# A change to a kernel

A Trainium2 kernel in raw Bass. Each change is traced through the code before it is run; then its result is given, and at the end why.

## The inputs

From the reference program:

~~~python
D_MODEL = 1024
BATCH = 1
SEQ = 512
DEPTH = 2
D_MIX = D_MODEL
HEAD_DIM = 64
H_FOX = 6
FOX_W = H_FOX * HEAD_DIM
CONV_GROUPS = 4
CONV_W = CONV_GROUPS * HEAD_DIM
CONV_K = 3
H_MLA = 6
Q_LORA = 256
KV_LORA = 256
QK_NOPE = 64
QK_ROPE = 32
V_DIM = 64
MLA_W = H_MLA * V_DIM
N_OUT_HEADS = D_MIX // HEAD_DIM
IN_W = 3 * FOX_W + H_FOX + 3 * CONV_W + Q_LORA + KV_LORA + QK_ROPE
ROPE_THETA = 10000.0
Q_BLOCK = 128
D_FF = 2816
N_EXPERTS = 8
TOP_K = 2
D_EXPERT = 3584
MOE_BLOCK = 128
N_DENSE = (DEPTH + 1) // 2
N_MOE = DEPTH // 2
ALPHA = (2 * DEPTH) ** 0.25
BETA = (8 * DEPTH) ** -0.25
LN_EPS = 1e-5
RMS_EPS = 1e-6
kernel_name = 'hybrid_fox_conv_mla_deepnorm_moe'
_drawn_inputs = setup_inputs
def setup_inputs(seed: int = 0) -> dict:
    key = jax.random.key(seed)
    ks = jax.random.split(key, 24)
    def nrm(k, shape, scale):
        return jax.random.normal(k, shape, jnp.float32) * scale
    return {
        'x': nrm(ks[0], (BATCH, SEQ, D_MODEL), 1.0),
        'c': nrm(ks[1], (BATCH, D_MODEL), 1.0),
        'w_mod': nrm(ks[2], (DEPTH, D_MODEL, 6 * D_MODEL), 0.3 * D_MODEL ** -0.5),
        'b_mod': nrm(ks[3], (DEPTH, 6 * D_MODEL), 0.02),
        'w_in': nrm(ks[4], (DEPTH, D_MODEL, IN_W), D_MODEL ** -0.5),
        'b_fgate': jnp.linspace(1.0, 5.0, H_FOX, dtype=jnp.float32)[None, :] + nrm(ks[5], (DEPTH, H_FOX), 0.1),
        'w_conv': nrm(ks[6], (DEPTH, CONV_K, CONV_W), CONV_K ** -0.5),
        'q_norm_g': 1.0 + nrm(ks[7], (DEPTH, Q_LORA), 0.02),
        'kv_norm_g': 1.0 + nrm(ks[8], (DEPTH, KV_LORA), 0.02),
        'w_uq': nrm(ks[9], (DEPTH, Q_LORA, H_MLA * (QK_NOPE + QK_ROPE)), Q_LORA ** -0.5),
        'w_ukv': nrm(ks[10], (DEPTH, KV_LORA, H_MLA * (QK_NOPE + V_DIM)), KV_LORA ** -0.5),
        'head_norm_g': 1.0 + nrm(ks[11], (DEPTH, D_MIX), 0.02),
        'w_o': nrm(ks[12], (DEPTH, D_MIX, D_MODEL), BETA * D_MIX ** -0.5),
        'ln1_g': 1.0 + nrm(ks[13], (DEPTH, D_MODEL), 0.02),
        'ln1_b': nrm(ks[14], (DEPTH, D_MODEL), 0.02),
        'ln2_g': 1.0 + nrm(ks[15], (DEPTH, D_MODEL), 0.02),
        'ln2_b': nrm(ks[16], (DEPTH, D_MODEL), 0.02),
        'ffn_w_gate': nrm(ks[17], (N_DENSE, D_MODEL, D_FF), D_MODEL ** -0.5),
        'ffn_w_up': nrm(ks[18], (N_DENSE, D_MODEL, D_FF), D_MODEL ** -0.5),
        'ffn_w_down': nrm(ks[19], (N_DENSE, D_FF, D_MODEL), BETA * D_FF ** -0.5),
        'router_w': nrm(ks[20], (N_MOE, D_MODEL, N_EXPERTS), D_MODEL ** -0.5),
        'exp_w_gate': nrm(ks[21], (N_MOE, N_EXPERTS, D_MODEL, D_EXPERT), D_MODEL ** -0.5),
        'exp_w_up': nrm(ks[22], (N_MOE, N_EXPERTS, D_MODEL, D_EXPERT), D_MODEL ** -0.5),
        'exp_w_down': nrm(ks[23], (N_MOE, N_EXPERTS, D_EXPERT, D_MODEL), BETA * D_EXPERT ** -0.5),
    }
def setup_inputs(seed=0):
    import zlib
    import numpy as np
    out = dict(_drawn_inputs(seed))
    spreads = {}
    factors = {'q_norm_g': 8.0, 'kv_norm_g': 5.372, 'head_norm_g': 4.138}
    for name, (base, spread) in spreads.items():
        noise = np.random.default_rng([zlib.crc32(name.encode()), seed]).standard_normal(out[name].shape)
        drawn = base * np.exp(spread * noise) if base else spread * noise
        out[name] = jnp.asarray(drawn.astype(out[name].dtype))
    for name, factor in factors.items():
        out[name] = (out[name] * factor).astype(out[name].dtype)
    return out
~~~

## The kernel

This version passes the check below. Parts that the changes do not touch are left out, as marked.

~~~python
import concourse.bass as bass
from concourse import mybir
from contextlib import ExitStack
P = 128
T, D = 512, 1024
TC, DC = T // P, D // P
NL = 2
HEADS, HD = 6, 64
KQ_MLA = 96
ROPE = 32
IN_W = 2470
FF, FE, NE = 2816, 3584, 8
# ... lines 13 to 18 left out
C_ID, C_ONE, C_TRI, C_STRI, C_MASK, C_COS, C_SIN, C_IOTA, C_REV, C_ROW, C_EPS = (
    0, 128, 256, 384, 512, 640, 704, 768, 1280, 1288, 1296)
C_W = 1300
RING = 6
# ... lines 23 to 30 left out
def program(nc, a, out, ybuf):
    fp32, f32r, i32, u32 = mybir.dt.float32, mybir.dt.float32r, mybir.dt.int32, mybir.dt.uint32
    ACT, ALU, AX = mybir.ActivationFunctionType, mybir.AluOpType, mybir.AxisListType
    ds = bass.ds
    MUL, ADD, SUB, MAX, MIN = ALU.mult, ALU.add, ALU.subtract, ALU.max, ALU.min
    ctx = ExitStack()
    with ctx:
        start = (nc.sbuf_base + 31) // 32 * 32
        used = [start]
        def at(name, shape, dt, offset=None):
            size = 4
            for n in shape[1:]:
                size *= n
            if offset is None:
                offset = used[0]
                used[0] += (size + 31) // 32 * 32
            return nc.alloc_sbuf_tensor_at(name, shape, dt, offset=offset)
        sems = {}
        def sem(name):
            if name not in sems:
                sems[name] = ctx.enter_context(nc.semaphore(name))
            return sems[name]
        X = at("X", [P, TC, D], fp32)
        XL = at("XL", [P, TC, D], f32r, start)
        HTH = at("HTH", [P, DC, T], f32r)
        hth_at = start + 16384
        HTL = at("HTL", [P, DC, T], f32r)
        htl_at = hth_at + 16384
        RAW = [at(f"RAW{i}", [P, UNIT], fp32) for i in range(RING)]
        WH = [at(f"WH{i}", [P, UNIT], f32r) for i in range(RING)]
# ... lines 61 to 67 stand in the diff
        CACT = at("CACT", [P, DC], fp32)
# ... lines 69 to 78 stand in the diff
        BNS = at("BNS", [P, 2, 12], fp32)
        MV = at("MV", [P, 2, 2], fp32)
        LNS = at("LNS", [P, 2, 2], fp32)
        RW = at("RW", [P, DC, NE], fp32)
        RWH = at("RWH", [P, DC, NE], f32r)
# ... lines 84 to 89 stand in the diff
        arena = used[0]
        QA = at("QA", [P, HEADS, TC, KQ_MLA], fp32)
        KA = at("KA", [P, HEADS, TC, KQ_MLA], fp32)
        VA = at("VA", [P, HEADS, TC, HD], fp32)
        zr_at = used[0]
        ZR = at("ZR", [P, TC, ZW], fp32)
        oa_at = used[0]
        OA = at("OA", [P, TC, 16, HD], fp32)
        assert used[0] <= nc.sbuf_usable_end, (used[0], nc.sbuf_usable_end)
        MACC = [at(f"MACC{i}", [P, D], fp32, oa_at + 4096 * i) for i in range(2)]
        MODW = [at(f"MODW{i}", [P, D], fp32, oa_at + 4096 * (2 + i)) for i in range(2)]
# ... lines 101 to 103 left out
        QT = [at(f"QT{i}", [P, T], fp32, hth_at + 8192 + 2048 * i) for i in range(2)]
        KT = [at(f"KT{i}", [P, T], fp32, hth_at + 12288 + 2048 * i) for i in range(2)]
        SQ = [at(f"SQ{i}", [P, TC, KQ_MLA], fp32, zr_at + 3072 * i) for i in range(2)]
        SK = [at(f"SK{i}", [P, TC, KQ_MLA], fp32, zr_at + 3072 * i + 1536) for i in range(2)]
        PR = [at(f"PR{i}", [P, T], fp32, zr_at + 6144 + 2048 * i) for i in range(2)]
        PTS = [at(f"PTS{i}", [P, T], fp32, zr_at + 10240 + 2048 * i) for i in range(2)]
        RTMP = at("RTMP", [P, 4, HEADS * TC * 16], fp32, zr_at + 14336)
        WCV = at("WCV", [P, 3, 256], fp32, oa_at + 8192)
        OSQ = at("OSQ", [P, TC, D], fp32, arena)
        ACC = at("ACC", [P, DC, T], fp32, arena)
        HAH = at("HAH", [P, 2, T], f32r, arena + 16384)
        HAL = at("HAL", [P, 2, T], f32r, arena + 20480)
# ... lines 116 to 122 stand in the diff
        assert arena + 45056 + 16384 <= nc.sbuf_usable_end
        PS = ctx.enter_context(nc.psum_tensor("PS", [P, 8, 512], fp32))
        w_in = a["w_in"].rearrange("l (k p) n -> l p k n", p=P)
        w_mod = a["w_mod"].rearrange("l (k p) n -> l p k n", p=P)
# ... lines 127 to 137 left out
        def load(eng, c, d6, src, k, n):
            if c >= RING:
                eng.wait_ge(split, c - RING + 1 + RING * d6)
            dst = RAW[c % RING][:, 0:k * n].rearrange("p (k n) -> p k n", k=k)
            eng.dma_start(dst, src).then_inc(raw_ready[c % RING], 16)
        def round_unit(eng, c, d6, n=UNIT):
# ... lines 144 to 148 left out
        def rest_unit(eng, c, d6, n=UNIT):
            s = c % RING
            eng.wait_ge(rounded, c + 1 + RING * d6)
            eng.tensor_tensor(WL[s][:, 0:n], RAW[s][:, 0:n], WH[s][:, 0:n].bitcast(fp32), SUB).then_inc(split, 1)
# ... lines 153 to 159 left out
        te_t, te_a, te_h, te_l = sem("te_transposed"), sem("te_scaled"), sem("te_rounded"), sem("te_split")
        TE = {}
        for l in range(NL):
            for j, (stage, _) in enumerate([("h1", 8), ("c", 4), ("o", 8), ("h2", 8)]):
                TE[stage, l] = 28 * l + [0, 8, 12, 20][j]
        TE_X = 28 * NL
        def te_scale(eng, m, md, bank, n, scale, bias=0.0):
            eng.wait_ge(te_t, m + 1 + md)
            if m >= 2:
                eng.wait_ge(te_l, m - 1 + md)
            eng.activation(TMP[:, m % 2, 0:n], PS[:, bank, 0:n], ACT.Identity, bias=bias, scale=scale).then_inc(te_a, 1)
        def te_split(eng, m, md, k, n):
            eng.wait_ge(te_a, m + 1 + md)
            eng.tensor_copy(HTH[:, k, 0:n], TMP[:, m % 2, 0:n]).then_inc(te_h, 1)
            eng.wait_ge(te_h, m + 1 + md)
            eng.tensor_tensor(HTL[:, k, 0:n], TMP[:, m % 2, 0:n], HTH[:, k, 0:n].bitcast(fp32), SUB).then_inc(te_l, 1)
        def te_transposes(eng, m, bank, srcs):
# ... lines 177 to 182 stand in the diff
        MOD_WHEN = {(0, 0): [2], (0, 1): [3], (0, 2): [4], (0, 3): [5], (0, 4): [6, 7],
                    (1, 0): [8], (1, 1): [9], (1, 2): [10], (1, 3): [11], (1, 4): []}
        def mod_bank(c, j):
            return ((c + 1) % 2) * 4 + (2 if c < 4 else j * 2)
        def mod_load(eng, q):
# ... lines 188 to 192 left out
            eng.dma_start(MACC[q % 2][0:1, :], a["b_mod"][l:l + 1, s * D:(s + 1) * D]).then_inc(macc_init, 16)
            for k in range(DC):
# ... lines 195 to 197 left out
                eng.dma_start(MODW[m % 2][:, :], w_mod[l, :, k, s * D:(s + 1) * D]).then_inc(modw_ready[m % 2], 16)
        def mod_sum(eng, q):
            eng.wait_ge(macc_init, 16 * (q + 1))
            for k in range(DC):
# ... lines 202 to 205 left out
                eng.scalar_tensor_tensor(out=MACC[q % 2][:, :], in0=MODW[m % 2][:, :], scalar=CACT[:, k:k + 1],
                                         in1=MACC[q % 2][:, :], op0=MUL, op1=ADD).then_inc(modw_used, 1)
# ... lines 208 to 227 left out
        def shift_col(l, j, k):
            return MODC[:, 4 * l + 2 * j, k:k + 1]
        def scale_col(l, j, k):
            return MODC[:, 4 * l + 2 * j + 1, k:k + 1]
# ... lines 232 to 240 left out
        osq, on_sum, on_sqrt, on_rd, on_done = (sem("on_" + s) for s in ("sq", "sum", "sqrt", "rd", "done"))
        ln_v, ln_s, ln_n, ln_x, lnr_load = (sem("ln_" + s) for s in ("var", "sqrt", "norm", "x", "rows"))
# ... lines 243 to 247 left out
        def stage_head(eng, hb, h, p, K, wait):
# ... lines 249 to 251 left out
            eng.tensor_copy(SK[p][:, :, 0:K], KA[:, ds(h, 1), :, 0:K]).then_inc(A["staged"], 1)
        def att_tq(eng, hb, p, K, first=False):
# ... lines 254 to 264 left out
        def att_score(eng, hb, i, p, K, first=False):
# ... lines 266 to 271 left out
        def att_tp(eng, hb, i, wait=True):
# ... lines 273 to 287 left out
        def att_pe(eng, l, g):
# ... lines 289 to 309 left out
            if g == 0:
                eng.wait_ge(gate_q, 2 * (l + 1))
                eng.wait_ge(te_l, TE["c", l] + 4)
# ... lines 313 to 323 left out
        def att_act(eng, l, g):
            K, b = (HD + 2, KQ_MLA)[g], ATT(l, g)
            def qev(hb, p):
                eng.wait_ge(A["tq"], hb + 1)
                eng.copy(QT[p][0:K, :], PS[0:K, 6, :]).then_inc(A["qev"], 1)
# ... lines 329 to 335 left out
            def pev(hb, i, wait=True):
# ... lines 337 to 340 left out
                eng.copy(PTS[i % 2][:, 0:n], PS[:, 4 + i % 2, 0:n]).then_inc(A["pev"], 1)
# ... lines 342 to 361 left out
        def att_dve(eng, l, g):
# ... lines 363 to 366 left out
            def soft(hb, i, p):
                eng.wait_ge(A["score"], 4 * hb + i + 1)
                diag = PS[:, i, i * P:(i + 1) * P]
                eng.tensor_tensor(diag, diag, CST[:, C_MASK:C_MASK + P], ADD).then_inc(A["mask"], 1)
# ... lines 371 to 409 left out
        def ln_dve(eng, n, src, ready, dst_last=None):
            def tail(i):
# ... lines 412 to 417 left out
                eng.tensor_tensor(X[:, i, :], X[:, i, :], LNR[:, 1, :], ADD).then_inc(ln_x, 1)
            for i in range(TC):
# ... lines 420 to 427 left out
                eng.scalar_tensor_tensor(out=X[:, i, :], in0=X[:, i, :], scalar=ALPHA, in1=t[:, :],
                                         op0=MUL, op1=ADD).then_inc(ln_bn, 1)
# ... lines 430 to 445 left out
        def ln_act(eng, n):
            for i in range(TC):
                m = 4 * n + i
                eng.wait_ge(ln_bn, 5 * m + 5)
                eng.activation(LNS[:, i % 2, 0:1], MV[:, i % 2, 1:2], ACT.Sqrt, bias=CST[:, C_EPS:C_EPS + 1]).then_inc(ln_s, 1)
                eng.wait_ge(ln_v, m + 1)
                eng.activation(X[:, i, :], X[:, i, :], ACT.Identity, bias=LNS[:, i % 2, 1:2],
                               scale=LNS[:, i % 2, 0:1]).then_inc(ln_n, 1)
        def ln_rows(eng, n):
# ... lines 455 to 459 left out
            else:
                eng.wait_ge(y_st, CLEARED + 16 * NE)
            for j, name in enumerate((f"ln{w + 1}_g", f"ln{w + 1}_b")):
                eng.dma_start(LNR[:, j, :], a[name][l:l + 1, :].to_broadcast([P, D])).then_inc(lnr_load, 16)
        silu_done, hm_done, hh_done, hl_done = (sem(s) for s in ("silu", "h_product", "h_rounded", "h_split"))
# ... lines 465 to 471 stand in the diff
            def unit(s, g, j):
                return s.base + 4 + j, s.G * s.e + g - 1
            def unit0(s, j):
                return s.base + j, s.G * s.e
            def last(s, j):
                return s.base + 4 + j, s.G * s.e + s.G - 1
# ... lines 478 to 484 stand in the diff
                for w in range(2):
                    for half in range(2):
                        c, d = units(2 * w + half)
                        if half == 0 and not first:
                            eng.wait_ge(hm_done if w else silu_done, sw.gb + g)
                        eng.wait_ge(split, used_at((c, d)))
                        s = c % RING
                        for fc in range(2):
                            for kk in range(4):
                                k, o = 4 * half + kk, kk * 256 + fc * P
                                for j, (wt, xt) in enumerate(((WH, xh), (WL, xh), (WH, xl))):
                                    ins = eng.matmul(PS[:, 2 * w + fc, 0:N], wt[s][:, o:o + P], xt[:, k, 0:N],
                                                     start=(k == 0 and j == 0), stop=(k == DC - 1 and j == 2))
                        ins.then_inc(unit_used, 1)
            def down(g, units):
                (c0, d0), (c1, d1) = units(4), units(5)
                eng.wait_ge(hl_done, sw.gb + g + 1)
                eng.wait_ge(split, used_at((c1, d1)))
                for dc in range(DC):
                    if small:
                        o = PS[:, 4 + dc // 2, dc % 2 * 256:dc % 2 * 256 + N]
                    else:
                        eng.wait_ge(dtaken, DC * (sw.gb + g) + DC + dc - 3)
# ... lines 508 to 520 left out
                else:
                    ins.then_inc(dpart, 1)
                    eng.wait_ge(dpart, DC * (sw.gb + g + 1))
                    eng.sem_inc(unit_used, 1)
            if small:
                for b in range(4):
                    ins = eng.matmul(PS[:, 4 + b, :], ZERO[:, 0:P], ZERO[:, :], start=True, stop=False,
                                     skip_group_check=True)
                ins.then_inc(dpart, DC * sw.G)
            gate_up(0, sw.unit0, True)
# ... lines 531 to 538 stand in the diff
            def body(g, first):
                for j in range(2):
                    round_unit(eng, *sw.unit(g, j))
                silu0(g - 1, first)
                for j in range(2, 4):
                    round_unit(eng, *sw.unit(g, j))
                if not first:
                    eng.wait_ge(unit_used, used_at(sw.unit(g - 1, 5)))
                rounded_h(g - 1)
                for j in range(4, 6):
                    round_unit(eng, *sw.unit(g, j))
            def silu0(g, first):
                if first:
                    eng.wait_ge(unit_used, used_at(sw.unit0(1)))
                else:
                    eng.wait_ge(hl_done, sw.gb + g)
                    eng.wait_ge(unit_used, used_at(sw.unit(g, 1)))
                eng.activation(SIL[:, :, 0:N], PS[:, 0:2, 0:N], ACT.Silu).then_inc(silu_done, 1)
            for j in range(4):
                round_unit(eng, *sw.unit0(j))
            body(1, True)
            with eng.Fori(2, sw.G) as g:
                body(g, False)
            silu0(sw.G - 1, False)
            eng.wait_ge(unit_used, used_at(sw.unit(sw.G - 1, 5)))
# ... lines 564 to 570 stand in the diff
                up = PS[:, 2:4, 0:N]
                eng.tensor_tensor(SIL[:, :, 0:N], SIL[:, :, 0:N], up, MUL).then_inc(hm_done, 1)
            def low_h(g):
                eng.wait_ge(hh_done, sw.gb + g + 1)
                eng.tensor_tensor(HAL[:, :, 0:N], SIL[:, :, 0:N], HAH[:, :, 0:N].bitcast(fp32), SUB).then_inc(hl_done, 1)
            def take_down(g, units):
                for dc in range(DC):
                    eng.wait_ge(dpart, DC * (sw.gb + g) + dc + 1)
                    eng.tensor_tensor(ACC[:, dc, 0:N], ACC[:, dc, 0:N], PS[:, 4 + dc % 4, 0:N], ADD).then_inc(dtaken, 1)
# ... lines 580 to 589 left out
            if not small:
                eng.memset(ACC[:, :, 0:N], 0.0).then_inc(dve_acc, 1)
                eng.wait_ge(dve_acc, sw.x + 1)
            for j in range(4):
                rest_unit(eng, *sw.unit0(j))
            body(1, True)
            with eng.Fori(2, sw.G) as g:
# ... lines 597 to 607 stand in the diff
                    ins = eng.tensor_copy(ACC[:, 2 * b:2 * b + 2, 0:N],
                                          PS[:, 4 + b, :].rearrange("p (a n) -> p a n", a=2)[:, :, 0:N])
                ins.then_inc(dtaken, DC * sw.G)
            else:
                take_down(sw.G - 1, None)
            if small:
                eng.sem_inc(dve_acc, 1)
            eng.wait_ge(dtaken, DC * (sw.gb + sw.G + 1))
            eng.sem_inc(acc_done, 1)
        dve_acc, ht_done = sem("acc_cleared"), sem("h_transposed")
        def narrow_pe(eng, sw):
            def gate_up(g, units, w, first):
                for half in range(2):
                    c, d = units(2 * w + half)
                    if half == 0 and not first:
                        eng.wait_ge(hm_done if w else silu_done, sw.gb + g)
# ... lines 624 to 631 left out
            def turn(g):
                eng.wait_ge(hm_done, sw.gb + g + 1)
# ... lines 634 to 636 left out
            def down(g, units):
                eng.wait_ge(hl_done, sw.gb + g + 1)
# ... lines 639 to 646 left out
            for b in range(2):
                ins = eng.matmul(PS[:, 4 + b, :], ZERO[:, 0:P], ZERO[:, :], start=True, stop=False,
                                 skip_group_check=True)
            ins.then_inc(dpart, DC * sw.G)
            for w in range(2):
                gate_up(0, sw.unit0, w, True)
            with eng.Fori(1, sw.G) as g:
                gate_up(g, lambda j: sw.unit(g, j), 0, False)
# ... lines 655 to 661 stand in the diff
            def silu(g, gate):
                eng.wait_ge(unit_used, gate)
                eng.activation(SIL[:, 0, 0:256], PS[:, 0, 0:256], ACT.Silu).then_inc(silu_done, 1)
            def rounded_h(g):
                eng.wait_ge(ht_done, sw.e * sw.G + g + 1)
                eng.activation(HAH[:, :, 0:P], PS[:, 1, 0:256].rearrange("p (f n) -> p f n", n=P), ACT.Copy).then_inc(hh_done, 1)
            def body(g, first):
                for j in range(2):
                    round_unit(eng, *sw.unit(g, j))
                if not first:
                    eng.wait_ge(hl_done, sw.gb + g - 1)
                silu(g - 1, used_at(sw.unit0(1) if first else sw.unit(g - 1, 1)))
                for j in range(2, 4):
                    round_unit(eng, *sw.unit(g, j))
                if not first:
                    eng.wait_ge(unit_used, used_at(sw.unit(g - 1, 5)))
                rounded_h(g - 1)
                for j in range(4, 6):
                    round_unit(eng, *sw.unit(g, j))
            for j in range(4):
                round_unit(eng, *sw.unit0(j))
            body(1, True)
            with eng.Fori(2, sw.G) as g:
# ... lines 685 to 694 stand in the diff
                eng.wait_ge(unit_used, up)
                eng.tensor_tensor(SIL[:, 0, 0:256], SIL[:, 0, 0:256], PS[:, 2, 0:256], MUL).then_inc(hm_done, 1)
            def low_h(g):
                eng.wait_ge(hh_done, sw.gb + g + 1)
                eng.tensor_tensor(HAL[:, :, 0:P], PS[:, 1, 0:256].rearrange("p (f n) -> p f n", n=P),
                                  HAH[:, :, 0:P].bitcast(fp32), SUB).then_inc(hl_done, 1)
            def body(g, first):
                for j in range(2):
                    rest_unit(eng, *sw.unit(g, j))
                product(g - 1, used_at(sw.unit0(3) if first else sw.unit(g - 1, 3)))
                for j in range(2, 4):
                    rest_unit(eng, *sw.unit(g, j))
                low_h(g - 1)
                for j in range(4, 6):
                    rest_unit(eng, *sw.unit(g, j))
            for j in range(4):
                rest_unit(eng, *sw.unit0(j))
# ... lines 712 to 721 stand in the diff
        def swi_load(eng, kind, sw):
            up, dn = up_w[kind], dn_w[kind]
            e = sw.e
            def gu(units, g):
                for w in range(2):
                    for half in range(2):
                        load(eng, *units(2 * w + half), up[w][:, ds(e * DC + 4 * half, 4), ds(g * 256, 256)], 4, 256)
            def dn_(units, g):
                for fc in range(2):
                    load(eng, *units(4 + fc), dn[:, ds(e * 2 * sw.G + 2 * g + fc, 1), :], 1, D)
            gu(sw.unit0, 0)
            with eng.Fori(1, sw.G) as g:
                gu(lambda j: sw.unit(g, j), g)
                dn_(lambda j: sw.unit(g, j), g - 1)
            dn_(lambda j: sw.last(j - 4), sw.G - 1)
        def by_width(eng, count, body, widths=WIDTHS):
# ... lines 738 to 752 left out
        def _(sp):
            sp.dma_start(CST[:, :], a["consts"]).then_inc(loads, 16)
            sp.dma_start(VROW[0:8, :], a["c"].rearrange("b (k p) -> (b k) p", p=P)).then_inc(loads, 16)
            sp.dma_start(VROW[8:12, :], a["q_norm_g"].rearrange("l (k p) -> (l k) p", p=P)).then_inc(loads, 16)
            sp.dma_start(VROW[12:16, :], a["kv_norm_g"].rearrange("l (k p) -> (l k) p", p=P)).then_inc(loads, 16)
            sp.dma_start(VROW[16:32, :], a["head_norm_g"].rearrange("l (k p) -> (l k) p", p=P)).then_inc(loads, 16)
            sp.dma_start(X[:, :, :], x_d).then_inc(loads, 16)
            for l in range(NL):
                sp.dma_start(BF[:, l, :], a["b_fgate"][l:l + 1, :].to_broadcast([P, HEADS])).then_inc(loads, 16)
            sp.dma_start(RW[:, :, :], a["router_w"][0].rearrange("(k p) e -> p k e", p=P)).then_inc(loads, 16)
            sp.wait_ge(modw_used, 12)
            for l in range(NL):
                b = BASE[l]
                for c in range(5):
                    n = win_cols(c)
                    for u in range(4):
                        load(sp, b + 4 * c + u, 0, w_in[l, :, 2 * u:2 * u + 2, 512 * c:512 * c + n], 2, n)
                for j, (w, o) in enumerate(((w_uq, 0), (w_uq, 480), (w_ukv, 0), (w_ukv, 512))):
# ... lines 771 to 776 stand in the diff
                else:
                    with sp.Fori(0, NE) as e:
                        swi_load(sp, 1, Swi(SWI_BASE[1], EXP_G, FFN_G, 1, e))
            for i in range(TC):
                sp.wait_ge(ln_x, 12 + i + 1)
                sp.dma_start(out_d[:, i, :], X[:, i, :]).then_inc(sem("out_stored"), 16)
            sp.wait_ge(sem("out_stored"), 16 * TC)
        @block.gpsimd
        def _(pool):
            step = [0]
            def link(ins):
                step[0] += 1
                ins.then_inc(pool_step, 1)
                pool.wait_ge(pool_step, step[0])
            mod_load(pool, 0)
            mod_load(pool, 1)
            for l in range(NL):
# ... lines 794 to 797 left out
                for c in range(5):
                    for q in MOD_WHEN[l, c]:
                        if l == 1:
                            pool.wait_ge(te_t, TE["o", 0] + 8)
# ... lines 802 to 834 left out
            for i in range(TC):
                if i >= 2:
                    pool.wait_ge(ln_bn, 5 * (12 + i - 2) + 1)
                else:
                    pool.wait_ge(y_t, 4 * NE)
# ... lines 840 to 844 left out
        def _(act):
            act.wait_ge(vrow_t, 1)
            act.activation(CACT[:, :], PS[:, 0, 0:DC], ACT.Silu).then_inc(y_out, 4)
            act.copy(VCOL[:, :], PS[:, 0, DC:32]).then_inc(vcol, 1)
            for l in range(NL):
# ... lines 850 to 857 left out
                def z_take(c):
                    for i in range(TC):
                        bank = c % 2 * 4 + i
                        act.wait_ge(unit_used, b + 4 * c + 4)
                        src = PS[:, bank, :]
# ... lines 863 to 887 left out
                act.activation(FG[:, 2, :], FG[:, 2, :], ACT.Ln, bias=1.0).then_inc(gate_l, 1)
# ... lines 889 to 894 left out
                act.activation(SS[:, 0, 0:8], SS[:, 0, 0:8], ACT.Sqrt, bias=CST[:, C_EPS + 1:C_EPS + 2],
                               scale=1.0 / 256).then_inc(rstd_s, 1)
# ... lines 897 to 902 left out
                for j in range(4):
                    for i in range(TC):
                        act.wait_ge(unit_used, b + 20 + j + 1)
                        src = PS[:, j % 2 * 4 + i, :]
# ... lines 907 to 926 left out
                act.activation(SS[:, 1, :], SS[:, 1, :], ACT.Sqrt, bias=CST[:, C_EPS + 1:C_EPS + 2],
                               scale=1.0 / HD).then_inc(on_sqrt, 1)
                for k in range(DC):
                    g = VCOL[:, 8 + 8 * l + O_ORDER[k]:8 + 8 * l + O_ORDER[k] + 1]
                    te_scale(act, TE["o", l] + k, 0, k, T, g)
                for n in range(30, 32):
                    round_unit(act, b + n, 0)
                ln_act(act, 2 * l)
# ... lines 935 to 956 stand in the diff
                    else:
                        act.wait_ge(y_t, 4 * e + sb + 1)
                    if sb == 0:
                        act.wait_ge(y_st, CLEARED + 16 * e)
                    ins = act.copy(YT[:, sb, 0:512], PS[:, 4 + sb % 2 * 2, :])
                    ins.then_inc(y_out, 1 if sb < blocks - 1 else 5 - blocks)
                act.wait_ge(sem("y_out_dve"), 4 * e + 8)
                act.wait_ge(y_out, 4 * e + 8)
                yv = ybuf.rearrange("(b p) d -> p b d", p=P)
                act.dma_start(yv[:, ds(4 * e, blocks), :], YT[:, 0:blocks, :]).then_inc(y_st, 16)
            expert(act, body)
            ln_act(act, 3)
            act.wait_ge(y_st, CLEARED + 16 * NE)
        @block.vector
        def _(dv):
            def link(ins):
                steps["dve"] += 1
                ins.then_inc(dve, 1)
                dv.wait_ge(dve, steps["dve"])
            dv.memset(ZERO[:, :].bitcast(fp32), 0.0).then_inc(zero_done, 1)
            dv.sem_inc(dtaken, DC)
# ... lines 978 to 982 left out
            for l in range(NL):
# ... lines 984 to 1004 left out
                dv.scalar_tensor_tensor(out=FG[:, 3, :], in0=FG[:, 0, :], scalar=0.0, in1=FG[:, 2, :],
                                        op0=MIN, op1=SUB).then_inc(gate_f, 1)
# ... lines 1007 to 1015 left out
                dv.tensor_tensor(KRO[:, :, 16:32], kt[2], kt[3], ADD).then_inc(kr_done, 1)
# ... lines 1017 to 1039 left out
                dv.tensor_tensor(q1, rt[0], rt[1], SUB).then_inc(rope_done, 1)
                dv.tensor_tensor(q2, rt[2], rt[3], ADD).then_inc(rope_done, 1)
                dv.wait_ge(A["staged"], ATT(l, 1))
                dv.tensor_copy(KA[:, :, :, 64:96], KRO[:, :, :].unsqueeze(1).to_broadcast([P, HEADS, TC, ROPE])).then_inc(rope_done, 1)
# ... lines 1044 to 1046 left out
                for i in range(TC):
                    dv.wait_ge(osq, 4 * l + i + 1)
                    dv.tensor_reduce(SS[:, 1, 16 * i:16 * i + 16], OSQ[:, i, :].rearrange("p (h d) -> p h d", d=HD),
                                     AX.X, ADD).then_inc(on_sum, 1)
# ... lines 1051 to 1053 left out
                for i in range(TC):
                    dv.tensor_tensor(OA[:, i, :, :], OA[:, i, :, :],
                                     SS[:, 1, 16 * i:16 * i + 16].unsqueeze(2).to_broadcast([P, 16, HD]), MUL).then_inc(on_done, 1)
# ... lines 1057 to 1066 left out
            dv.tensor_tensor(RWL[:, :, :], RW[:, :, :], RWH[:, :, :].bitcast(fp32), SUB).then_inc(sem("router_split"), 1)
            v8 = [RT8[:, j, :].rearrange("p (i e) -> p i e", e=NE) for j in range(10)]
# ... lines 1069 to 1075 left out
            for c in range(2):
                link(dv.tensor_reduce(v1[c], v8[0], AX.X, MAX))
                link(dv.tensor_tensor(v8[1], v8[0], b1(c), ALU.is_equal))
                link(dv.tensor_tensor(v8[1], v8[1], rev, MUL))
                link(dv.tensor_reduce(v1[2], v8[1], AX.X, MAX))
                link(dv.tensor_tensor(v8[3 + c], b1(2), rev, ALU.is_equal))
                if c == 0:
                    link(dv.scalar_tensor_tensor(out=RT8[:, 0, :], in0=RT8[:, 3, :], scalar=-3.0 * BIG, in1=RT8[:, 0, :],
                                                 op0=MUL, op1=ADD))
            dv.tensor_tensor(v1[4], v1[1], v1[0], SUB).then_inc(sem("route_diff"), 1)
            dv.tensor_tensor(RT8[:, 5, :], RT8[:, 3, :], RT8[:, 4, :], ADD).then_inc(sem("chosen"), 1)
            dv.wait_ge(sem("route_exp"), 1)
            link(dv.tensor_scalar(v1[6], v1[5], 1.0, None, ADD))
            link(dv.reciprocal(v1[6], v1[6]))
            link(dv.tensor_tensor(v1[7], v1[5], v1[6], MUL))
            dv.wait_ge(sem("places"), 1)
# ... lines 1092 to 1098 stand in the diff
                link(dv.tensor_reduce(v1[2], v8[8], AX.X, ADD))
                link(dv.tensor_copy(ROWI[:, c, :], v1[2]))
# ... lines 1101 to 1115 stand in the diff
                    else:
                        dv.wait_ge(y_t, 4 * e + sb + 1)
                    if sb == 0:
                        dv.wait_ge(y_st, CLEARED + 16 * e)
                    ins = dv.tensor_copy(YT[:, sb, 512:1024], PS[:, 5 + sb % 2 * 2, :])
                    ins.then_inc(sem("y_out_dve"), 1 if sb < blocks - 1 else 5 - blocks)
# ... lines 1122 to 1124 left out
            link(dv.tensor_tensor(X[:, :, :], XH[:, :, :].bitcast(fp32), XL[:, :, :].bitcast(fp32), ADD))
            def ready(i):
                dv.wait_ge(sem(f"y_back{i % 2}"), 32 * (i // 2 + 1))
                y0, y1 = YG[i % 2]
                link(dv.tensor_scalar(y0[:, :], y0[:, :], RT1[:, 6, i:i + 1], None, MUL))
                link(dv.scalar_tensor_tensor(out=y0[:, :], in0=y1[:, :], scalar=RT1[:, 7, i:i + 1], in1=y0[:, :],
# ... lines 1131 to 1133 left out
        def _(pe):
            pe.wait_ge(loads, 16 * 9)
            pe.transpose(PS[:, 0, 0:32], VROW[:, :], CST[0:32, C_ID:C_ID + 32]).then_inc(vrow_t, 1)
# ... lines 1137 to 1139 left out
            for l in range(NL):
# ... lines 1141 to 1151 left out
                pe.wait_ge(te_l, TE["h1", l] + 8)
# ... lines 1153 to 1208 left out
                pe.wait_ge(te_l, TE["o", l] + 8)
# ... lines 1210 to 1224 left out
                pe.wait_ge(te_l, TE["h2", l] + 8)
                if l == 0:
                    swi_pe(pe, Swi(SWI_BASE[0], FFN_G, 0, 0), T)
            pe.wait_ge(sem("router_split"), 1)
            for i in range(TC):
                for k in range(DC):
                    for j, (ht, wt) in enumerate(((HTH, RWH), (HTH, RWL), (HTL, RWH))):
                        ins = pe.matmul(PS[:, 0, i * NE:(i + 1) * NE], ht[:, k, i * P:(i + 1) * P], wt[:, k, :],
# ... lines 1233 to 1235 left out
            for i in range(TC + 1):
                for j in range(min(i + 1, TC)):
                    w = CST[:, C_STRI:C_STRI + P] if j == i else ones
                    ins = pe.matmul(PS[:, 1, i * NE:(i + 1) * NE], w, RT8[:, 5, j * NE:(j + 1) * NE],
                                    start=(j == 0), stop=(j == min(i, TC - 1)))
# ... lines 1241 to 1267 stand in the diff
                        pe.wait_ge(sem("y_out_dve"), 4 * e + sb + 3)
                    for k in range(DC):
                        ins = pe.transpose(PS[:, 4 + sb % 2 * 2 + k // 4, k % 4 * P:(k % 4 + 1) * P],
                                           ACC[:, k, sb * P:(sb + 1) * P], ident)
                    ins.then_inc(y_t, 1 if sb < blocks - 1 else 5 - blocks)
# ... lines 1273 to 1295 left out
def kernel(**inputs):
# ... lines 1297 to 1307 left out
    ybuf = nc.dram_tensor("expert_rows", (NE * T, D), mb.dt.float32, kind="Internal").ap()
    program(nc, aps, out, ybuf)
    return run(nc, [arrays], core_ids=[0]).results[0]["out"]
~~~

## The check

Each version is built for the chip and then run in the instruction-level simulator with its race detector on. The run must end, and the outputs must be finite and agree with the reference within bounds. A version can fail by a data race, a semaphore race, a deadlock, NaN or inf, wrong values, a read of memory that it has not written, or a refusal by the build. The simulator fills memory that was never written with NaN and refuses most reads of bytes that still belong to an earlier tile. The race detector takes semaphore waits and drains, with what follows from them, as order. Queue order serves between TensorE's matmuls and transposes, except in the row-tile case below; on another engine it does not order a compute instruction's write after an earlier compute instruction's read, whatever the distance. It also counts as data races, when nothing orders them, two engines on one PSUM bank and 32-partition quadrant, reads included; two matmuls from different row tiles of one tiling mode into one bank and quadrant; and two Pool instructions in which different Q7 cores both read or both write the same 16 partitions, the cores being counted from each operand's start partition. A wait on an engine's compute instruction covers its earlier compute instructions. Most reads of SBUF or PSUM bytes last written under another tensor's name are refused, padding included.

## Change 1, to the kernel above

~~~diff
--- before.py
+++ after.py
@@ -61,7 +61,9 @@
         WL = [at(f"WL{i}", [P, UNIT], f32r) for i in range(RING)]
         CST = at("CST", [P, C_W], fp32)
         TMP = at("TMP", [P, 2, T], fp32)
+        xg_at = used[0]
         GB = at("GB", [P, 2, D], fp32)
+        XG = at("XG", [P, D], fp32, xg_at)
         ident = CST[:, C_ID:C_ID + P]
         ones = CST[:, C_ONE:C_ONE + P]
         VROW = at("VROW", [32, P], fp32)
@@ -69,10 +71,13 @@
         VCOL = at("VCOL", [P, 24], fp32)
         MODC = at("MODC", [P, 2 * NL * 2, DC], fp32)
         BF = at("BF", [P, NL, HEADS], fp32)
+        sel_at = used[0]
         FG = at("FG", [P, 4, TC * HEADS], fp32)
         SS = at("SS", [P, 2, 64], fp32)
         KRO = at("KRO", [P, TC, ROPE], fp32)
         RTK = at("RTK", [P, 4, 64], fp32)
+        SEL = at("SEL", [P, TC, P], f32r, sel_at)
+        assert used[0] - sel_at >= 4 * TC * P
         NM = at("NM", [P, 2, TC], fp32)
         RSUM = at("RSUM", [P, 2, TC], fp32)
         RD = at("RD", [P, 2, TC], fp32)
@@ -84,6 +89,7 @@
         RWL = at("RWL", [P, DC, NE], f32r)
         RT8 = at("RT8", [P, 10, TC * NE], fp32)
         RT1 = at("RT1", [P, 8, TC], fp32)
+        PLACE = at("PLACE", [P, TC, NE + 1], fp32)
         CNT = at("CNT", [P, NE], i32)
         ROWI = at("ROWI", [P, 2, TC], u32)
         ZERO = at("ZERO", [P, 512], f32r)
@@ -116,7 +122,6 @@
         SIL = at("SIL", [P, 2, T], fp32, arena + 24576)
         LT = [at(f"LT{i}", [P, D], fp32, arena + 16384 + 4096 * i) for i in range(2)]
         LNR = at("LNR", [P, 2, D], fp32, arena + 24576)
-        SEL = at("SEL", [P, TC, T], f32r, arena + 16384)
         YT = at("YT", [P, TC, D], fp32, arena + 28672)
         XH = at("XH", [P, TC, D], f32r, arena + 45056)
         YG = [[at(f"YG{i}{j}", [P, D], fp32, arena + 8192 * i + 4096 * j) for j in range(2)] for i in range(2)]
@@ -177,6 +182,55 @@
             for i, s in enumerate(srcs):
                 ins = eng.transpose(PS[:, bank, i * P:(i + 1) * P], s, ident)
             ins.then_inc(te_t, 1)
+        sel_done, gathered, xg_a, xg_v = (sem(s) for s in ("selected", "rows_gathered", "rows_out_act", "rows_out_dve"))
+        def block_select(eng, e, j):
+            eng.wait_ge(gathered, 4 * e + j)
+            for i in range(TC):
+                ins = eng.tensor_scalar(SEL[:, i, :], CST[:, C_IOTA + j * P:C_IOTA + (j + 1) * P],
+                                        PLACE[:, i, ds(e, 1)], None, ALU.is_equal)
+            ins.then_inc(sel_done, 1)
+        def block_gather(eng, e, j, bank):
+            eng.wait_ge(sel_done, 4 * e + j + 1)
+            for h in range(2):
+                for i in range(TC):
+                    for z, xt in enumerate((XH, XL)):
+                        ins = eng.matmul(PS[:, bank + h, :], SEL[:, i, :], xt[:, i, h * 512:(h + 1) * 512],
+                                         start=(i == 0 and z == 0), stop=(i == TC - 1 and z == 1))
+            ins.then_inc(gathered, 1)
+        def block_rows(eng, e, j, bank, h):
+            eng.wait_ge(gathered, 4 * e + j + 1)
+            eng.wait_ge(te_t, TE_X + 2 * (4 * e + j))
+            dst, src = XG[:, h * 512:(h + 1) * 512], PS[:, bank + h, :]
+            (eng.copy(dst, src) if h == 0 else eng.tensor_copy(dst, src)).then_inc(xg_v if h else xg_a, 1)
+        def block_turn(eng, e, j, bank):
+            for h, done in enumerate((xg_a, xg_v)):
+                eng.wait_ge(done, 4 * e + j + 1)
+                for k in range(4):
+                    ins = eng.transpose(PS[:, bank + h, k * P:(k + 1) * P], XG[:, (4 * h + k) * P:(4 * h + k + 1) * P], ident)
+                ins.then_inc(te_t, 1)
+        def block_scale(eng, e, j, bank):
+            for h in range(2):
+                m = TE_X + 2 * (4 * e + j) + h
+                eng.wait_ge(te_t, m + 1)
+                eng.wait_ge(te_l, m - 1)
+                for k in range(4):
+                    ins = eng.activation(TMP[:, h, k * P:(k + 1) * P], PS[:, bank + h, k * P:(k + 1) * P], ACT.Identity,
+                                         bias=shift_col(1, 1, 4 * h + k), scale=scale_col(1, 1, 4 * h + k))
+                ins.then_inc(te_a, 1)
+        def block_split(eng, e, j):
+            for h in range(2):
+                m = TE_X + 2 * (4 * e + j) + h
+                hi, lo = (z[:, 4 * h:4 * h + 4, j * P:(j + 1) * P] for z in (HTH, HTL))
+                t = TMP[:, h, :].rearrange("p (k n) -> p k n", n=P)
+                eng.wait_ge(te_a, m + 1)
+                eng.tensor_copy(hi, t).then_inc(te_h, 1)
+                eng.wait_ge(te_h, m + 1)
+                eng.tensor_tensor(lo, t, hi.bitcast(fp32), SUB).then_inc(te_l, 1)
+        def no_blocks(eng, e, blocks, *counts):
+            if blocks < 4:
+                for s, base, k in counts:
+                    eng.wait_ge(s, base + k * (4 * e + blocks))
+                    eng.sem_inc(s, k * (4 - blocks))
         modw_ready = [sem("modw_ready0"), sem("modw_ready1")]
         modw_used, macc_init, macc_zero = sem("modw_used"), sem("macc_init"), sem("macc_zero")
         mod_red, mod_out = sem("mod_reduced"), sem("mod_out")
@@ -465,7 +519,7 @@
         dpart, dtaken, acc_done = sem("down_part"), sem("down_taken"), sem("acc_done")
         y_t, y_out, y_st = sem("y_transposed"), sem("y_out"), sem("y_stored")
         CLEARED = 16 * 4
-        sel_done, zero_done = sem("sel_done"), sem("zero_done")
+        zero_done = sem("zero_done")
         class Swi:
             def __init__(s, base, G, gb, x, e=0):
                 s.base, s.G, s.gb, s.x, s.e = base, G, gb + G * e, x + e, e
@@ -478,7 +532,7 @@
         def used_at(c_d):
             c, d = c_d
             return c + 1 + RING * d
-        def swi_pe(eng, sw, N):
+        def swi_pe(eng, sw, N, next_block=lambda sw: None):
             small = N <= 256
             xh, xl = HTH, HTL
             def gate_up(g, units, first):
@@ -531,8 +585,9 @@
             with eng.Fori(1, sw.G) as g:
                 gate_up(g, lambda j: sw.unit(g, j), False)
                 down(g - 1, lambda j: sw.unit(g, j))
+            next_block(sw)
             down(sw.G - 1, lambda j: sw.last(j - 4))
-        def swi_act(eng, sw, N):
+        def swi_act(eng, sw, N, next_block=lambda sw: None):
             def rounded_h(g):
                 eng.wait_ge(hm_done, sw.gb + g + 1)
                 eng.activation(HAH[:, :, 0:N], SIL[:, :, 0:N], ACT.Copy).then_inc(hh_done, 1)
@@ -564,7 +619,8 @@
             rounded_h(sw.G - 1)
             for j in range(2):
                 round_unit(eng, *sw.last(j))
-        def swi_dve(eng, sw, N):
+            next_block(sw)
+        def swi_dve(eng, sw, N, next_select=lambda sw: None, next_block=lambda sw: None):
             small = N <= 256
             def product(g):
                 eng.wait_ge(silu_done, sw.gb + g + 1)
@@ -597,11 +653,13 @@
                 body(g, False)
             if not small:
                 take_down(sw.G - 2, None)
+            next_select(sw)
             eng.wait_ge(unit_used, used_at(sw.unit(sw.G - 1, 3)))
             product(sw.G - 1)
             for j in range(2):
                 rest_unit(eng, *sw.last(j))
             low_h(sw.G - 1)
+            next_block(sw)
             if small:
                 eng.wait_ge(unit_used, used_at(sw.last(1)))
                 for b in range(4):
@@ -655,7 +713,9 @@
                 turn(g - 1)
                 gate_up(g, lambda j: sw.unit(g, j), 1, False)
                 down(g - 1, lambda j: sw.unit(g, j))
+            block_gather(eng, sw.e + 1, 0, 6)
             turn(sw.G - 1)
+            block_turn(eng, sw.e + 1, 0, 6)
             down(sw.G - 1, lambda j: sw.last(j - 4))
             eng.sem_inc(y_t, 4)
         def narrow_act(eng, sw):
@@ -685,10 +745,12 @@
                 body(g, False)
             eng.wait_ge(hl_done, sw.gb + sw.G - 1)
             silu(sw.G - 1, used_at(sw.unit(sw.G - 1, 1)))
+            block_rows(eng, sw.e + 1, 0, 6, 0)
             eng.wait_ge(unit_used, used_at(sw.unit(sw.G - 1, 5)))
             rounded_h(sw.G - 1)
             for j in range(2):
                 round_unit(eng, *sw.last(j))
+            block_scale(eng, sw.e + 1, 0, 6)
         def narrow_dve(eng, sw):
             def product(g, up):
                 eng.wait_ge(silu_done, sw.gb + g + 1)
@@ -712,10 +774,13 @@
             body(1, True)
             with eng.Fori(2, sw.G) as g:
                 body(g, False)
+            block_select(eng, sw.e + 1, 0)
             product(sw.G - 1, used_at(sw.unit(sw.G - 1, 3)))
+            block_rows(eng, sw.e + 1, 0, 6, 1)
             low_h(sw.G - 1)
             for j in range(2):
                 rest_unit(eng, *sw.last(j))
+            block_split(eng, sw.e + 1, 0)
             eng.sem_inc(dve_acc, 1)
             eng.sem_inc(dtaken, DC * sw.G)
             eng.sem_inc(acc_done, 1)
@@ -771,6 +836,12 @@
                     load(sp, b + 20 + j, 0, w[l, :, :, o:o + UP_COLS[j]], 2, UP_COLS[j])
                 for half in range(2):
                     for u in range(4):
+                        if l == 0 and half == 1 and u == 2:
+                            sp.wait_ge(zero_done, 1)
+                            for q in range(4):
+                                rows = ybuf.rearrange("(q p r) d -> q p (r d)", q=4, p=P)[q].rearrange("p (r d) -> p r d", d=512)
+                                sp.dma_start(rows, ZERO[:, :].bitcast(fp32).unsqueeze(1).to_broadcast([P, 16, 512])
+                                             ).then_inc(y_st, 16)
                         load(sp, b + 24 + 4 * half + u, 0, w_o[l, :, O_CHUNKS[u], half * 512:(half + 1) * 512], 2, 512)
                 if l == 0:
                     swi_load(sp, 0, Swi(SWI_BASE[0], FFN_G, 0, 0))
@@ -935,22 +1006,27 @@
                 for k in range(DC):
                     te_scale(act, TE["h2", l] + k, 0, k, T, scale_col(l, 1, k), shift_col(l, 1, k))
                 if l == 0:
-                    act.wait_ge(zero_done, 1)
-                    for q in range(4):
-                        rows = ybuf.rearrange("(q p r) d -> q p (r d)", q=4, p=P)[q].rearrange("p (r d) -> p r d", d=512)
-                        act.dma_start(rows, ZERO[:, :].bitcast(fp32).unsqueeze(1).to_broadcast([P, 16, 512])
-                                       ).then_inc(y_st, 16)
                     swi_act(act, Swi(SWI_BASE[0], FFN_G, 0, 0), T)
             act.activation(RWH[:, :, :], RW[:, :, :], ACT.Copy).then_inc(sem("router_rounded"), 1)
             act.wait_ge(sem("route_diff"), 1)
             act.activation(RT1[:, 5, :], RT1[:, 4, :], ACT.Exp).then_inc(sem("route_exp"), 1)
             act.wait_ge(routed, 2)
             act.wait_ge(y_st, CLEARED)
+            block_rows(act, 0, 0, 6, 0)
+            block_scale(act, 0, 0, 6)
+            def next_block(sw):
+                block_rows(act, sw.e + 1, 0, 0, 0)
+                block_scale(act, sw.e + 1, 0, 0)
             def body(sw, e, N):
-                for k in range(DC):
-                    te_scale(act, TE_X + k, DC * e, k % 4, N, scale_col(1, 1, k), shift_col(1, 1, k))
                 blocks = (N + P - 1) // P
-                (narrow_act if N == P else swi_act)(*((act, sw) if N == P else (act, sw, N)))
+                for j in range(1, blocks):
+                    block_rows(act, e, j, 2, 0)
+                    block_scale(act, e, j, 2)
+                no_blocks(act, e, blocks, (xg_a, 0, 1), (te_a, TE_X, 2))
+                if N == P:
+                    narrow_act(act, sw)
+                else:
+                    swi_act(act, sw, N, next_block)
                 for sb in range(blocks):
                     if N == P:
                         act.wait_ge(unit_used, used_at(sw.last(1)))
@@ -1092,7 +1168,8 @@
             dv.tensor_copy(CNT[:, :], PS[:, 1, 32:40]).then_inc(routed, 1)
             link(dv.tensor_copy(RT8[:, 6, :], PS[:, 1, 0:32]))
             link(dv.scalar_tensor_tensor(out=RT8[:, 7, :], in0=RT8[:, 6, :], scalar=1.0, in1=RT8[:, 5, :], op0=ADD, op1=MUL))
-            link(dv.tensor_scalar(RT8[:, 7, :], RT8[:, 7, :], -1.0, None, ADD))
+            dv.memset(PLACE[:, :, NE:NE + 1], -1.0)
+            link(dv.tensor_scalar(PLACE[:, :, 0:NE], v8[7], -1.0, None, ADD))
             link(dv.tensor_tensor(v8[6], v8[6], row0, ADD))
             for c in range(2):
                 link(dv.tensor_tensor(RT8[:, 8, :], RT8[:, 6, :], RT8[:, 3 + c, :], MUL))
@@ -1101,15 +1178,23 @@
             link(dv.tensor_copy(XH[:, :, :], X[:, :, :]))
             link(dv.tensor_tensor(XL[:, :, :], X[:, :, :], XH[:, :, :].bitcast(fp32), SUB))
             dv.sem_inc(routed, 1)
-            iota = CST[:, C_IOTA:C_IOTA + T]
+            block_select(dv, 0, 0)
+            block_rows(dv, 0, 0, 6, 1)
+            block_split(dv, 0, 0)
+            def next_block(sw):
+                block_rows(dv, sw.e + 1, 0, 0, 1)
+                block_split(dv, sw.e + 1, 0)
             def body(sw, e, N):
-                for i in range(TC):
-                    ins = dv.tensor_scalar(SEL[:, i, 0:N], iota[:, 0:N], v8[7][:, i, ds(e, 1)], None, ALU.is_equal)
-                ins.then_inc(sel_done, 1)
-                for k in range(DC):
-                    te_split(dv, TE_X + k, DC * e, k, N)
                 blocks = (N + P - 1) // P
-                (narrow_dve if N == P else swi_dve)(*((dv, sw) if N == P else (dv, sw, N)))
+                for j in range(1, blocks):
+                    block_select(dv, e, j)
+                    block_rows(dv, e, j, 2, 1)
+                    block_split(dv, e, j)
+                no_blocks(dv, e, blocks, (sel_done, 0, 1), (xg_v, 0, 1), (te_h, TE_X, 2), (te_l, TE_X, 2))
+                if N == P:
+                    narrow_dve(dv, sw)
+                else:
+                    swi_dve(dv, sw, N, lambda sw: block_select(dv, sw.e + 1, 0), next_block)
                 for sb in range(blocks):
                     if N == P:
                         dv.wait_ge(unit_used, used_at(sw.last(1)))
@@ -1241,27 +1326,30 @@
             ins.then_inc(sem("places"), 1)
             pe.wait_ge(zero_done, 1)
             pe.wait_ge(routed, 2)
+            block_gather(pe, 0, 0, 6)
+            block_turn(pe, 0, 0, 6)
+            def next_block(sw):
+                pe.wait_ge(hm_done, sw.gb + sw.G)
+                block_gather(pe, sw.e + 1, 0, 0)
+                block_turn(pe, sw.e + 1, 0, 0)
             def body(sw, e, N):
-                pe.wait_ge(sel_done, e + 1)
-                for k in range(DC):
-                    if k >= 4:
-                        pe.wait_ge(te_a, TE_X + DC * e + k - 3)
-                    for i in range(TC):
-                        for j, xt in enumerate((XH, XL)):
-                            ins = pe.matmul(PS[:, k % 4, 0:N], xt[:, i, k * P:(k + 1) * P], SEL[:, i, 0:N],
-                                            start=(i == 0 and j == 0), stop=(i == TC - 1 and j == 1))
-                    ins.then_inc(te_t, 1)
+                blocks = (N + P - 1) // P
+                for j in range(1, blocks):
+                    if j > 1:
+                        pe.wait_ge(te_a, TE_X + 2 * (4 * e + j))
+                    block_gather(pe, e, j, 2)
+                    block_turn(pe, e, j, 2)
+                no_blocks(pe, e, blocks, (gathered, 0, 1), (te_t, TE_X, 2))
                 if N > P:
                     pe.sem_inc(ht_done, EXP_G)
                 pe.wait_ge(y_out, 4 * e + 4)
                 pe.wait_ge(sem("y_out_dve"), 4 * e + 4)
-                pe.wait_ge(te_l, TE_X + DC * e + DC)
+                pe.wait_ge(te_l, TE_X + 8 * e + 8)
                 if N == P:
                     narrow_pe(pe, sw)
                     return
-                swi_pe(pe, sw, N)
+                swi_pe(pe, sw, N, next_block)
                 pe.wait_ge(acc_done, e + 2)
-                blocks = (N + P - 1) // P
                 for sb in range(blocks):
                     if sb >= 2:
                         pe.wait_ge(y_out, 4 * e + sb + 3)
~~~

### Trace

1. Hunks in order. XG [P,D] laid on GB. SEL shrunk to [P,TC,P] on FG/SS/KRO/RTK. PLACE [P,4,9] new. Old SEL removed. New helpers block_select, block_gather, block_rows, block_turn, block_scale, block_split and no_blocks, with semaphores selected, rows_gathered, rows_out_act and rows_out_dve. swi_* and narrow_* get hooks that prepare block 0 of expert e+1 (banks 0,1 or 6,7). The ybuf clearing moves from ACT to SP. ACT, DVE and PE bodies build blocks 1.. in banks 2,3, and the TE_X counts become 8 per expert.

2. Space. Named buffers from X up to ZERO: X, HTH, HTL 49152; three rings of 6 × 4096 = 73728, taking UNIT as 1024 (4 × 256); CST 5216; TMP 4096; GB 8192; VROW 512; CACT 32. The small ones come to about 7392 before, and PLACE adds 144, padded to 160. `arena` is then about 148480 above `start`, and the arena assert needs 61440 more, about 209920. The buffers from QA to OA need slightly more, 62048, about 210528; against about 208 KiB a little over 2 KB remain, with `sbuf_base` not printed. Growth is 160 bytes. SEL: 384+512+512+1024 = 2432 ≥ 2048, so its assert holds.

3. Aliased bytes. XG covers only GB[:,0,:]. Does the final layer norm still need that half? The lines that read GB are left out; GB[:,1,:] is untouched. XG is written by both `block_rows` halves before `block_turn` reads it under the XG name, and every later use rewrites it. SEL is fully written by four `tensor_scalar`s before the gather. The last printed uses of SS (`on_done`), KRO (`rope_done`) and FG are in layer 1, and DVE's later `link` waits cover its own earlier reads before SEL is overwritten.

4. PLACE. `dv.memset(PLACE[:, :, NE:NE + 1], -1.0)` has no increment; is the read at e+1 = 8 ordered after it? The next `link` waits for a later DVE instruction, which covers the memset. Columns 0..7 come from `v8[7]` plus -1 in a linked instruction. Index 8 is inside width 9, and -1 never equals an iota value, so the phantom block selects zeros and stays finite.

5. Gather algebra. SEL is stationary [tokens, 128 rows] and XH/XL moving [tokens, 512], so PS[:, bank+h, :] is the chosen rows by 512 features. Each bank has one group of 8 matmuls with start first and stop last. Eight transposes give feature chunks 4h+k, scaled by `scale_col(1,1,4h+k)` and shifted by `shift_col`. Split writes HTH[:, 4h:4h+4, jP:(j+1)P]. Unfilled rows give the shift alone, as in the removed body. Four transposes in one bank accumulate nothing, so their bit clearing is harmless, as the Trainium skill's PSUM page says of packed transposes.

6. Counts at e=0. TE_X = 56. Block 0: ACT waits te_t≥56 and gathered≥1; PE's halves bring te_t to 57 and 58; scale h=0 waits te_t 57 and te_l 55, h=1 58 and 56. te_l = m-1 means split m-2 is done, so the TMP slot is free. Split raises te_h and te_l to 58. Block 1: block_rows waits te_t≥58, so the transposes no longer read XG.

7. Padding with blocks=1: PE waits gathered≥1 and te_t≥58, then adds 3 and 6, reaching 4 and 64. ACT brings xg_a to 4 and te_a to 64; DVE brings sel_done and xg_v to 4, te_h and te_l to 64. Can a padding increment satisfy a wait meant for a real one? Each is behind a wait for all real counts by the same engine, and the next real increment follows on that engine. For blocks=4 nothing is added. e=1 block 0 waits gathered≥4, sel_done≥5, te_t≥64: consistent. Last, e=8: gathered≥32, te_t≥120, given by e=7.

8. Banks, wide. `next_block` on PE waits `hm_done, sw.gb + sw.G`. That product followed silu_done, so banks 0,1 (silu) and 2,3 (up) are read out. The gather takes 0,1 and down stays in 4–7. Blocks 1.. of the next expert use 2,3, and for j>1 `te_a, TE_X + 2*(4e+j)` guards re-use. The next gate_up(0) has no silu wait, but `te_l, TE_X + 8*e + 8` precedes it and implies every scale read finished. Inside a block, ACT reads bank+0 and DVE bank+1 and each half's transposes wait for its own reader; no bank is shared.

9. Banks, narrow. Gather takes 6,7; down uses 4,5, turn bank 1. A previous wide expert's output copies from 6,7 are covered by PE's `y_out` and `y_out_dve` waits before `narrow_pe`. The later zeroing matmuls or y transposes on 6,7 come after the te_l wait of the next expert.

10. HTH overwritten while gate_up still reads it? Split follows te_a, which follows te_t from `block_turn`, which PE issues after the last gate_up. A wait on PE's transposes covers those matmuls. Reads by the next expert wait te_l. The final `X = XH + XL` overwrites XL bytes after DVE has passed block_split(8,0), hence after that gather.

11. Deadlock, wide. DVE: select, product, last rests, low_h, block_rows, split. ACT: silu, rounded_h, last rounds, block_rows, scale. PE: gather after the product, turn, then down. low_h needs rounded_h, which needs unit_used from down(G-2), issued before next_block; nothing on that path needs the last down. Does take_down(G-1) stall? It comes after DVE's next_block, and PE's down(G-1) needs only hl_done and the two splits, both issued earlier.

12. Deadlock, narrow. PE gathers after the loop; DVE's select precedes product. ACT does silu, block_rows, then rounded_h once turn(G-1) has run. xg_a and xg_v come before PE's block_turn needs anything from rounded_h, and low_h comes from DVE after its block_rows. No cycle.

13. Clearing. SP waits `zero_done`, set by DVE's early memset, and raises y_st by 64; ACT still has `act.wait_ge(y_st, CLEARED)` before any store. No other removed wait goes with the ACT lines: `zero_done` remains on PE.

14. Legality: GpSimd is not involved, the PSUM reads are on ACT and DVE, SBUF operands share start partition 0, and the moving width is 512, one bank.

15. Forecast: pass. The riskiest access is the early rewrite of HTH[:, :, 0:128] for e+1, closed by te_t behind gate_up plus `pe.wait_ge(te_l, TE_X + 8 * e + 8)`. What stays open is the hidden GB readers and the few-kilobyte space margin.

Verdict before the run: it passes the check (chance of passing: 83 in 100).

### Result

The version passed the check.

## Why change 1 passed

A near version failed with a semaphore race:

~~~text
SemaphoreRace: PE (I-12465) increments semaphore 109:te_transposed from 58 to 64 and is not ordered after Activation (I-2353)'s wait for it >= 57, which can be met by PE (I-12438) (incremented it to 57) and also by this update: on hardware the wait may pass after either.
~~~

From that version to this one:

~~~diff
--- before.py
+++ after.py
@@ -227,8 +227,9 @@
                 eng.wait_ge(te_h, m + 1)
                 eng.tensor_tensor(lo, t, hi.bitcast(fp32), SUB).then_inc(te_l, 1)
-        def no_blocks(eng, n, *sems_steps):
-            if n:
-                for s, k in sems_steps:
-                    eng.sem_inc(s, k * n)
+        def no_blocks(eng, e, blocks, *counts):
+            if blocks < 4:
+                for s, base, k in counts:
+                    eng.wait_ge(s, base + k * (4 * e + blocks))
+                    eng.sem_inc(s, k * (4 - blocks))
         modw_ready = [sem("modw_ready0"), sem("modw_ready1")]
         modw_used, macc_init, macc_zero = sem("modw_used"), sem("macc_init"), sem("macc_zero")
@@ -1022,5 +1023,5 @@
                     block_rows(act, e, j, 2, 0)
                     block_scale(act, e, j, 2)
-                no_blocks(act, 4 - blocks, (xg_a, 1), (te_a, 2))
+                no_blocks(act, e, blocks, (xg_a, 0, 1), (te_a, TE_X, 2))
                 if N == P:
                     narrow_act(act, sw)
@@ -1190,5 +1191,5 @@
                     block_rows(dv, e, j, 2, 1)
                     block_split(dv, e, j)
-                no_blocks(dv, 4 - blocks, (sel_done, 1), (xg_v, 1), (te_h, 2), (te_l, 2))
+                no_blocks(dv, e, blocks, (sel_done, 0, 1), (xg_v, 0, 1), (te_h, TE_X, 2), (te_l, TE_X, 2))
                 if N == P:
                     narrow_dve(dv, sw)
@@ -1339,5 +1340,5 @@
                     block_gather(pe, e, j, 2)
                     block_turn(pe, e, j, 2)
-                no_blocks(pe, 4 - blocks, (gathered, 1), (te_t, 2))
+                no_blocks(pe, e, blocks, (gathered, 0, 1), (te_t, TE_X, 2))
                 if N > P:
                     pe.sem_inc(ht_done, EXP_G)
~~~

The change could most easily break in the padding that lifts each semaphore to four blocks' worth. With `blocks` = 1 and e = 0, PE's two halves of `block_turn` raise te_t from 56 to 57 and 58, and the padding adds 6, giving 64. ACT's `block_scale` waits for 57 for h = 0.

The near version issued `eng.sem_inc(s, k * n)` with no wait in the helper before it. Its message names the race: PE's update from 58 to 64 "is not ordered after Activation (I-2353)'s wait for it >= 57", which I-12438 and this update can both meet. By the Trainium skill's PSUM page, a sequencer-only instruction waits only for dispatch of earlier engine instructions, so the padding could land while the transposes run. ACT could then read PSUM before they finish.

Here `eng.wait_ge(s, base + k * (4 * e + blocks))` stands first. For te_t it is 56 + 2 × 1 = 58, so both real increments land before the padding; the wait for 57 is then already met by the real count. The PE call passes `(gathered, 0, 1), (te_t, TE_X, 2)`, so `gathered` waits for 1 before its 3. The pass fits this; that the line alone separates the two runs follows from the diff.

On a chip. No chip run of this version is shown, and a pass in the simulator leaves that open.

The trace in hindsight. The forecast was right. Step 7 decided it: "Each is behind a wait for all real counts by the same engine". Its counts recompute: 58 then 64, e = 1 needing 4, 5 and 64, e = 8 needing 32 and 120.

Step 11 has false words: "down(G-1) needs only hl_done and the two splits". When not `small`, the only case with `take_down`, it also waits `dtaken, DC * (sw.gb + g) + DC + dc - 3`. `take_down(G-2)` already covers dc 0 to 3, and later chunks are freed as `take_down(G-1)` runs, so no cycle follows.

Two smaller wordings are also off. Step 1 says that the TE_X counts "become 8 per expert", but the removed body already used `DC * e` with DC = 8. Step 8 says that ACT reads bank+0 and DVE bank+1 and "no bank is shared", but `block_scale` has ACT read `bank + 1` too for h = 1. That read waits for te_t, which the transposes raise only after DVE's copy (xg_v), so it is ordered.

Step 3 on GB's readers, and step 2 on `sbuf_base` and on UNIT taken as 1024, rested on what is not printed. The pass settles both for this build, and finds no deadlock.

To carry over. When a change pads a semaphore with a bare `sem_inc` to keep counts uniform, check that the padding engine first waits for its own real increments on that semaphore, or that the padding is ordered after the waits meant for them, so the padding cannot meet such a wait in their place.
